# A change to a kernel

A Trainium2 kernel in raw Bass. Each change is traced through the code before it is run; then its result is given, and at the end why.

## The inputs

From the reference program:

~~~python
D_MODEL = 1024
BATCH = 1
SEQ = 128
DEPTH = 1
DEC_BATCH = 1
DEC_SEQ = 256
PAST_LEN = 128
GRID_W = 64
FOURIER_WIDTH = D_MODEL
N_FOURIER_GROUPS = 8
FOURIER_GROUP_DIM = FOURIER_WIDTH // N_FOURIER_GROUPS
N_RET_HEADS = D_MODEL // 256
RET_HEAD_DIM = 128
RET_WIDTH = N_RET_HEADS * RET_HEAD_DIM
CHUNK = 128
IN_WIDTH = FOURIER_WIDTH + 4 * RET_WIDTH + 2 * D_MODEL
N_EXPERTS = 64
N_EXPERT_GROUPS = 8
TOPK_GROUPS = 4
TOP_K = 8
EXPERT_DIM = 256
SHARED_DIM = 256
ROUTED_SCALE = 2.5
ROPE_BASE = 10000.0
EPS = 1e-6
kernel_name = 'hybrid_fnet_retention_moe_diffusion_step'
_drawn_inputs = setup_inputs
def setup_inputs(seed: int = 0) -> dict:
    key = jax.random.key(seed)
    ks = jax.random.split(key, 32)
    f32 = jnp.float32
    n = lambda i, shape, s: jax.random.normal(ks[i], shape, f32) * s
    gam = 1.0 - 2.0 ** (-5.0 - jnp.arange(N_RET_HEADS, dtype=f32))
    decay0 = jnp.log(gam) - jnp.log1p(-gam)
    st_shape = (DEC_BATCH, DEPTH, N_RET_HEADS, RET_HEAD_DIM, RET_HEAD_DIM)
    return {
        'x_prompt': n(0, (BATCH, SEQ, D_MODEL), 1.0),
        'x_sample': n(1, (DEC_BATCH, DEC_SEQ, D_MODEL), 1.0),
        'state_ret_fwd': n(2, st_shape, 0.5),
        'state_ret_bwd': n(3, st_shape, 0.5),
        'c': n(4, (DEC_BATCH, D_MODEL), 1.0),
        'c_ctx': n(5, (D_MODEL,), 1.0),
        'w_ada': n(6, (DEPTH, D_MODEL, 6 * D_MODEL), 0.5 * D_MODEL ** -0.5),
        'b_ada': n(7, (DEPTH, 6 * D_MODEL), 0.02),
        'norm1_g': 1.0 + n(8, (DEPTH, D_MODEL), 0.01),
        'norm2_g': 1.0 + n(9, (DEPTH, D_MODEL), 0.01),
        'w_in': n(10, (DEPTH, D_MODEL, IN_WIDTH), D_MODEL ** -0.5),
        'ret_decay_fwd': decay0[None] + n(11, (DEPTH, N_RET_HEADS), 0.01),
        'ret_decay_bwd': decay0[None] + n(12, (DEPTH, N_RET_HEADS), 0.01),
        'ret_gn_g': 1.0 + n(13, (DEPTH, RET_WIDTH), 0.01),
        'w_four_out': n(14, (DEPTH, FOURIER_WIDTH, D_MODEL), FOURIER_WIDTH ** -0.5),
        'w_ret_out': n(15, (DEPTH, RET_WIDTH, D_MODEL), RET_WIDTH ** -0.5),
        'w_out': n(16, (DEPTH, D_MODEL, D_MODEL), D_MODEL ** -0.5),
        'w_router': n(17, (DEPTH, D_MODEL, N_EXPERTS), D_MODEL ** -0.5),
        'router_bias': n(18, (DEPTH, N_EXPERTS), 0.01),
        'w_exp_gate': n(19, (DEPTH, N_EXPERTS, D_MODEL, EXPERT_DIM), D_MODEL ** -0.5),
        'w_exp_up': n(20, (DEPTH, N_EXPERTS, D_MODEL, EXPERT_DIM), D_MODEL ** -0.5),
        'w_exp_down': n(21, (DEPTH, N_EXPERTS, EXPERT_DIM, D_MODEL), EXPERT_DIM ** -0.5),
        'w_shared_gate': n(22, (DEPTH, D_MODEL, SHARED_DIM), D_MODEL ** -0.5),
        'w_shared_up': n(23, (DEPTH, D_MODEL, SHARED_DIM), D_MODEL ** -0.5),
        'w_shared_down': n(24, (DEPTH, SHARED_DIM, D_MODEL), SHARED_DIM ** -0.5),
        'final_norm_g': 1.0 + n(25, (D_MODEL,), 0.01),
    }
def setup_inputs(seed=0):
    import zlib
    import numpy as np
    out = dict(_drawn_inputs(seed))
    spreads = {}
    factors = {'state_ret_fwd': 5.785,
     'state_ret_bwd': 4.86,
     'norm1_g': 5.297,
     'norm2_g': 3.075,
     'ret_gn_g': 6.639,
     'final_norm_g': 5.604}
    for name, (base, spread) in spreads.items():
        noise = np.random.default_rng([zlib.crc32(name.encode()), seed]).standard_normal(out[name].shape)
        drawn = base * np.exp(spread * noise) if base else spread * noise
        out[name] = __import__('jax').numpy.asarray(drawn.astype(out[name].dtype))
    for name, factor in factors.items():
        out[name] = (out[name] * factor).astype(out[name].dtype)
    return out
~~~

## The kernel

This version passes the check below. Parts that the changes do not touch are left out, as marked.

~~~python
import numpy as np
import concourse.bass as bass
from concourse import mybir
from concourse.alu_op_type import AluOpType as ALU
from contextlib import ExitStack
F32 = mybir.dt.float32
BF16 = mybir.dt.bfloat16
I32 = mybir.dt.int32
ACT = mybir.ActivationFunctionType
AX = mybir.AxisListType
P = 128
D = 1024
KC = D // P
CTX, LAT = 128, 256
T = CTX + LAT
TT = T // P
HC, HL = CTX // 2 + 1, LAT // 2 + 1
HALF = HL + HC
H = 4
RW = H * P
G = 8
E = 64
EG = 8
TOPG = 4
ED = 256
# ... lines 26 to 38 left out
CELL = 2048
PIECE = 2 * CELL
NPIECE_SLOTS = 6
NSLOT = 4
EXPERT = 3 * CELL
# ... lines 44 to 46 left out
BANKS = 8
def constants():
# ... lines 49 to 80 left out
    at, out, n = {}, [], 0
    for k in ["ident", "cols"] + [k for k in parts if k not in ("ident", "cols")]:
        v = parts[k]
        at[k] = (n, n + v.shape[1])
# ... lines 85 to 89 left out
    return np.concatenate([np.maximum(delta, 0), np.maximum(-delta, 0)], 1).astype(np.float32)
# ... lines 91 to 99 stand in the diff
    out.extend([("cols1", "V"), ("sc10", "V")] + h1 + [("sc1t0", "V"), ("sc11", "V"), ("sc1t1", "V")])
    out.extend([("u00", "A"), ("sh10", "V"), ("sh11", "V"), ("u01", "A"), ("sh1t0", "V"), ("sh1t1", "V"), ("u02", "A"),
# ... lines 102 to 106 left out
    for n, eng in (("q", "V"), ("k", "V"), ("v", "A"), ("sw", "A")):
# ... lines 108 to 116 left out
    for t in (1, 2):
        out.extend([(f"o{t}", "V"), (f"cross_f{t}", "V"), (f"cross_b{t}", "V")])
    for m in range(KC):
# ... lines 120 to 142 stand in the diff
TURN = {}
for _n, (_name, _eng) in enumerate(TILES):
    TURN[_name] = sum(e == _eng for _, e in TILES[:_n + 1])
LAST_READ = {f"ada{i}": f"{name}{i % 2}" for name, i0 in (("sh1", 0), ("sc1", 2)) for i in (i0, i0 + 1)}
# ... lines 147 to 150 left out
def trunk_kernel(nc, A, outs, consts, dists):
    y_prompt, y_sample, new_f, new_b = outs
    ctx = ExitStack()
    with ctx:
# ... lines 155 to 157 left out
        C = sb("consts_sb", [P, NCONST])
        x = sb("x", [P, TT, D])
        hT = sb("hT", [P, KC, T])
        U = sb("U", [P, 3072])
        Fm = sb("Fm", [P, 3072])
        VG = sb("VG", [P, 3072])
        QK = sb("QK", [P, 3072])
        DT = sb("DT", [P, H, 3 * P])
        MB = sb("MB", [P, 1024])
        S0 = sb("S0", [P, 2, H, P])
        AB = sb("AB", [P, 2, 768])
        work = sb("work", [P, 1024])
        small = sb("small", [P, 320])
# ... lines 171 to 184 left out
        def sem(name):
            if name not in sems:
                sems[name] = ctx.enter_context(nc.semaphore(name))
            return sems[name]
# ... lines 189 to 191 left out
        ident = const("ident")
# ... lines 193 to 195 left out
        k_nat = U[:, 1536:3072].rearrange("p (t n) -> p t n", t=TT)
# ... lines 197 to 204 left out
        kw = AB[:, :, 0:512]
        halves_of = VG[:, 0:8 * HALF].rearrange("p (b g n) -> p b g n", b=2, g=2)
        lg = small[:, 0:8]
        pw = small[:, 8:32].rearrange("p (c h) -> p c h", c=6)
# ... lines 209 to 223 left out
        hT_scaled = Fm[:, :].rearrange("p (k t) -> p k t", k=KC)
# ... lines 225 to 236 left out
        S0f = S0[:, :, :, :].rearrange("p a h e -> p (a h e)")
# ... lines 238 to 246 left out
        parts_b = thirds(AB1[:, 512:1536]) + thirds(DTf[:, 0:1024])
        at = CONST_AT["dft_chan"][0]
        bias = C[0:1, at:at + D]
        SECTION = {
# ... lines 251 to 257 stand in the diff
        g2_rows = rows_of(U, 0)
        HN = [VG[:, 0:1024], VG[:, 1024:2048], VG[:, 2048:3072]]
        sg_w = Fm[:, 0:2048].rearrange("p (k f) -> p k f", k=KC)
        su_w = QK[:, 1024:3072].rearrange("p (k f) -> p k f", k=KC)
# ... lines 262 to 266 left out
        sg = VG[:, 0:256]
# ... lines 268 to 279 left out
        s_silu = AB1[:, 0:256]
        s_hid = [AB1[:, 256:512], AB1[:, 512:768], AB1[:, 768:1024]]
# ... lines 282 to 287 left out
        rankT = U[0:E, 2048:2048 + T]
        rankT_bf = U[0:E, 2048 + T:2048 + T + T // 2].bitcast(BF16)
        rank_f = MB[:, 768:768 + T // 2].bitcast(BF16)
        expert_f = S0f[:, 0:E]
# ... lines 292 to 297 left out
        shift = rg[:, 261:262]
        over = rg[0:E, 264:264 + NOVER]
        since, mine, rounds, ahead = [rg[0:E, 280 + n * P:280 + (n + 1) * P] for n in range(4)]
# ... lines 301 to 313 left out
        w_eu = A["w_exp_up"].rearrange("o e (p k) f -> (o e p) (k f)", p=P)
# ... lines 315 to 329 stand in the diff
                    w[:, 2 * CELL:3 * CELL].rearrange("p (j d) -> p j d", j=2))
        def emptied(eng, name):
# ... lines 332 to 338 stand in the diff
            eng.sem_inc(sem(signal), 1)
        def column(table, b):
            return table[:, b:b + 1] if isinstance(b, int) else table[:, bass.ds(b, 1)]
        def further_rounds(eng, body):
            eng.wait_ge(sem("table_ready"), 1)
# ... lines 344 to 347 left out
        def load_gate_up(sp, row, e, landed):
            w = ring[:, e * EXPERT:(e + 1) * EXPERT]
            src = (lambda a: a[row:row + P, :]) if isinstance(row, int) else (lambda a: a[bass.ds(row, P), :])
            sp.dma_start(w[:, 0:CELL], src(w_eg)).then_inc(sem(landed), 16)
            sp.dma_start(w[:, CELL:2 * CELL], src(w_eu)).then_inc(sem(landed), 16)
        def load_down(sp, row, e, landed):
            w = ring[:, e * EXPERT:(e + 1) * EXPERT]
# ... lines 355 to 363 stand in the diff
            sp.dma_start(cond[:, 1, :], A["c"].rearrange("o (p k) -> (o p) k", p=P)).then_inc(sem("cond_in"), 16)
# ... lines 365 to 377 stand in the diff
                elif name.startswith("win"):
                    i = int(name[3:])
                    sp.dma_start(dst, w_in[:, :, i * 512:(i + 1) * 512]).then_inc(landed, 16)
                elif name.startswith("four"):
                    i = int(name[4:])
                    sp.dma_start(dst, w_four[:, :, i * 512:(i + 1) * 512]).then_inc(landed, 16)
                elif name.startswith("out"):
                    i = int(name[3:])
                    sp.dma_start(dst, w_out[:, :, i * 512:(i + 1) * 512]).then_inc(landed, 16)
                else:
                    sp.dma_start(piece(name).rearrange("p (k n) -> p k n", k=H), w_ret).then_inc(landed, 16)
            computed(sp, "fo7")
            sp.dma_start(sg_w, w_sg).then_inc(sem("shared_in"), 16)
            sp.dma_start(sd_w[0], w_sd[:, 0, :]).then_inc(sem("shared_in"), 16)
            def first_expert(e, parts):
                at = e * EXPERT
# ... lines 394 to 450 left out
        def _(pool):
# ... lines 452 to 484 left out
            emptied(pool, "sc_lat3")
            pool.dma_start(wr, A["w_router"].rearrange("o (p k) e -> (o p) k e", p=P)).then_inc(sem("router_in"), 16)
# ... lines 487 to 492 stand in the diff
            store_row("sh2")
            load_columns("sh2", shift_2)
# ... lines 495 to 525 left out
        def _(pe):
            mm = nc.tensor.matmul
            turn = [0]
            def bank(name):
                n = TILE_AT[name]
                assert n == turn[0], (name, TILES[turn[0]])
                turn[0] += 1
                if n >= BANKS:
                    before, eng = TILES[n - BANKS]
                    pe.wait_ge(sem(f"emptied_{eng}"), TURN[before])
                return ps[n % BANKS]
            def done(ins):
                ins.then_inc(sem("tile_done"), 1)
# ... lines 539 to 570 left out
            def projected(tile, w, h, t):
                w = w.rearrange("p (k n) -> p k n", k=KC)
                o = bank(tile)
                for k in range(KC):
                    ins = mm(o[:, :], h[:, k, t * P:(t + 1) * P], w[:, k, :], start=(k == 0), stop=(k == KC - 1))
                done(ins)
            def features(tile, w, m, rhs, kc):
                o = bank(tile)
                for k in range(kc):
                    ins = mm(o[:, 0:T], w[:, k, m * P:(m + 1) * P], rhs[:, k, :], start=(k == 0), stop=(k == kc - 1))
# ... lines 581 to 589 stand in the diff
            row_turned("sh1", 1)
            projected("u02", win0, hT_scaled, 2)
# ... lines 592 to 649 left out
                pe.wait_ge(sem("kw_ready"), d + 1)
# ... lines 651 to 684 left out
            def row_of(name):
                _, parts, _, bias = SECTION[name]
                o = bank(f"{name}s")
                pe.wait_ge(sem(f"{name}_weighed"), 4)
                if bias is not None:
                    pe.wait_ge(sem(f"{name}_bias_in"), 16)
                for q in range(4):
                    ins = mm(o[q * 32:(q + 1) * 32, :], cols[:, 11:12].broadcast_to([P, 32]), parts[q], start=True, stop=(bias is None))
                if bias is not None:
                    for q in range(4):
                        ins = mm(o[q * 32:(q + 1) * 32, :], cols[0:1, 11:12].broadcast_to([1, 32]), bias[:, q % 2 * 512:(q % 2 + 1) * 512],
                                 start=False, stop=True)
                done(ins)
            emptied(pe, "ce3")
            for m in range(KC):
# ... lines 700 to 705 left out
                if m == 5:
                    for t in range(TT):
                        pe.wait_ge(sem("ret_ready"), t + 1)
                        o = bank(f"retT{t}")
# ... lines 710 to 735 stand in the diff
# ... lines 736 to 751 left out
            def logits_T(t):
# ... lines 753 to 759 left out
                done(ins)
            def logits(t):
# ... lines 762 to 773 stand in the diff
                o = bank(f"sd{t}{n}")
                for j in range(2):
# ... lines 776 to 790 stand in the diff
            turned_back(0)
            logits_T(0)
# ... lines 793 to 807 stand in the diff
                    k = table.shape[0]
                    ins = mm(o[i * m:(i + 1) * m, 0:rows.shape[1]], table[:, at + i:at + i + 1].broadcast_to([k, m]), rows, start=True, stop=True)
# ... lines 810 to 819 left out
            o = bank("count")
# ... lines 821 to 826 stand in the diff
            for t in range(TT):
# ... lines 828 to 852 stand in the diff
# ... lines 853 to 856 left out
            lo = bank("tokens0a")
            hi = bank("tokens0b")
# ... lines 859 to 874 stand in the diff
                if p > 2:
# ... lines 876 to 887 stand in the diff
                        ins = mm(ps[0][n * SLOTS:(n + 1) * SLOTS, :], xT[:, k, n * SLOTS:(n + 1) * SLOTS], expert(2 * s + n)[0][:, k, :, :],
                                 start=(k == 0), stop=(k == KC - 1))
# ... lines 890 to 896 stand in the diff
                    ins = nc.tensor.transpose(ps[1][:, j * P:(j + 1) * P], hid[:, j:ED:2], ident)
                ins.then_inc(sem("hidT_done"), 1)
            def down(p):
                s = p % 2
                pe.wait_ge(sem("hidT_ready"), p + 1)
# ... lines 902 to 907 stand in the diff
                            ins = mm(ps[2 + h][n * SLOTS:(n + 1) * SLOTS, :], hidT[:, j, n * SLOTS:(n + 1) * SLOTS],
# ... lines 909 to 953 left out
            def scatter(p):
# ... lines 955 to 960 stand in the diff
# ... lines 961 to 1028 left out
        def _(act):
# ... lines 1030 to 1035 left out
            def tile(name):
                act.wait_ge(sem("tile_done"), TILE_AT[name] + 1)
                return ps[TILE_AT[name] % BANKS]
# ... lines 1039 to 1041 left out
                ins.then_inc(sem("emptied_A"), 1)
# ... lines 1043 to 1057 left out
                nc.scalar.mul(hT_scaled[:, k, :], o[:, 0:T], gain_in[:, k:k + 1]).then_inc(sem("emptied_M"), 1)
            for k in range(1, KC, 2):
                act.wait_ge(sem("scale_ready"), k // 4 + 1)
                act.wait_ge(sem("emptied_M"), k // 2 + 1)
                nc.scalar.mul(hT_scaled[:, k, 0:CTX], hT_scaled[:, k, 0:CTX], scale_col[:, k, 0:1])
                nc.scalar.mul(hT_scaled[:, k, CTX:T], hT_scaled[:, k, CTX:T], scale_col[:, k, 1:2]).then_inc(sem("scaled_A"), 1)
            def projected(i, t):
                o = tile(f"u{i}{t}")
                emptied_by(nc.scalar.copy(u_nat[:, t, i * 512:(i + 1) * 512], o[:, :]), f"u{i}{t}")
# ... lines 1067 to 1098 left out
            nc.scalar.activation(DTf, DTf, ACT.Exp).then_inc(sem("decays"), 1)
            nc.scalar.activation(pw, pw, ACT.Exp).then_inc(sem("decays"), 1)
# ... lines 1101 to 1122 left out
            def squares(t):
                act.wait_ge(sem("x1_ready"), t + 1)
                nc.scalar.activation(junk[2], x[:, t, :], ACT.Square, accum_out=ssq[:, t:t + 1]).then_inc(sem("ssq2"), 1)
                act.wait_ge(sem("var2"), t + 1)
# ... lines 1127 to 1133 stand in the diff
                nc.scalar.mul(x_turn[t][:, 4:KC, :], src, rstd[:, t:t + 1]).then_inc(sem("normed2_high"), 1)
            def turned_2(t):
                o = tile(f"h2T{t}0")
                c = 0 if t == 0 else 1
                for k in range(4):
                    ins = nc.scalar.activation(hT[:, k, t * P:(t + 1) * P], o[:, k * P:(k + 1) * P], ACT.Identity,
                                               bias=shift_2[:, c, k:k + 1], scale=scale_2[:, c, k:k + 1])
# ... lines 1141 to 1147 left out
            def scores(t):
# ... lines 1149 to 1158 stand in the diff
            squares(0)
# ... lines 1160 to 1165 left out
            turned_back(0)
# ... lines 1167 to 1176 stand in the diff
            turned_back(2)
            shared_silu(2)
            shared_T(0)
            o = tile("rankT")
            nc.scalar.copy(rankT_bf, o[0:E, 0:T]).then_inc(sem("rankT_ready"), 1)
# ... lines 1182 to 1188 left out
            def silu(p):
# ... lines 1190 to 1192 left out
                nc.scalar.activation(sg, ps[0][:, 0:ED], ACT.Silu).then_inc(sem("silu_ready"), 1)
            def turned(p):
                for n in range(2):
                    act.wait_ge(sem("tokens_done"), p * 2 + (n - 1))
                    nc.scalar.copy(halves[n], ps[4 + n][:, :].rearrange("p (k s) -> p k s", k=4)).then_inc(sem("xT_ready"), 1)
# ... lines 1198 to 1238 left out
        def _(dve):
# ... lines 1240 to 1246 left out
            def tile(name):
                dve.wait_ge(sem("tile_done"), TILE_AT[name] + 1)
                return ps[TILE_AT[name] % BANKS]
            def emptied_by(ins, name):
                assert TURN[name] == turns[0] + 1, name
                turns[0] += 1
                ins.then_inc(sem("emptied_V"), 1)
            def weighed(name, j, c):
                i, parts, _, _ = SECTION[name]
                w = piece(f"ada{i + j}").rearrange("p (k n) -> p k n", k=KC)
                part = parts[2 * c + j]
                piece_landed(dve, f"ada{i + j}")
                link(v.tensor_scalar(part, w[:, 0, :], condr[:, 0, c:c + 1], None, ALU.mult))
                for k in range(1, KC):
                    ins = v.scalar_tensor_tensor(part, w[:, k, :], condr[:, k, c:c + 1], part, ALU.mult, ALU.add)
                    if k < KC - 1:
                        link(ins)
                ins.then_inc(sem(f"{name}_weighed"), 1)
            def row_of(name):
                o = tile(f"{name}s")
                if name == "g1":
# ... lines 1268 to 1275 stand in the diff
            dve.wait_ge(sem("std1"), 1)
# ... lines 1277 to 1285 left out
            def columns_of(name, j, out, base):
# ... lines 1287 to 1289 left out
                dve.wait_ge(sem("emptied_V"), turns[0])
# ... lines 1291 to 1293 left out
            dve.wait_ge(sem("emptied_V"), turns[0])
# ... lines 1295 to 1299 left out
                v.tensor_scalar(hT_scaled[:, k, :], o[:, 0:T], gain_in[:, k:k + 1], None, ALU.mult).then_inc(sem("emptied_N"), 1)
# ... lines 1301 to 1304 left out
                    dve.wait_ge(sem("emptied_N"), k // 2 + 1)
                    v.tensor_scalar(hT_scaled[:, k, 0:CTX], hT_scaled[:, k, 0:CTX], scale_col[:, k, 0:1], None, ALU.mult)
                    v.tensor_scalar(hT_scaled[:, k, CTX:T], hT_scaled[:, k, CTX:T], scale_col[:, k, 1:2], None, ALU.mult).then_inc(sem("scaled_V"), 1)
# ... lines 1308 to 1322 left out
            dve.wait_ge(sem("emptied_V"), turns[0])
# ... lines 1324 to 1343 left out
                dve.wait_ge(sem("emptied_V"), TURN[f"pos{2 * j}"])
# ... lines 1345 to 1382 left out
            v.tensor_copy(cbf[:, 0, :], const("before")).then_inc(sem("cbf_ready"), 1)
            v.memset(cbf[:, 1, :], 1.0).then_inc(sem("cbf_ready"), 1)
            v.tensor_copy(ident_bf[:, :], ident[0:E, 0:E]).then_inc(sem("cbf_ready"), 1)
            for name, nat in (("q", q_nat), ("k", k_nat)):
                for t in range(TT):
# ... lines 1388 to 1403 left out
                    emptied_by(ins, f"{name}{t}")
                    dve.wait_ge(sem("emptied_V"), turns[0])
# ... lines 1406 to 1417 stand in the diff
                                       DT[:, :, P:2 * P], ALU.mult), "sc_ctx")
# ... lines 1419 to 1424 left out
            for t in range(TT):
# ... lines 1426 to 1428 left out
                dve.wait_ge(sem("emptied_V"), turns[0])
                if t:
                    for d, name in ((0, "cross_f"), (1, "cross_b")):
# ... lines 1432 to 1434 left out
                        dve.wait_ge(sem("emptied_V"), turns[0])
# ... lines 1436 to 1450 left out
            for m in range(KC):
                o = tile(f"fo{m}")
                dve.wait_ge(sem("emptied_A"), TURN[f"gf{m}"])
                ins = v.tensor_tensor(mergedT[:, m, :], o[:, 0:T], tmpg[:, m % 2, :], ALU.mult)
                emptied_by(ins, f"fo{m}")
                if m == 5:
                    dve.wait_ge(sem("gn_in"), 16)
# ... lines 1458 to 1467 stand in the diff
                emptied_by(ins, f"ro{m}")
# ... lines 1469 to 1484 stand in the diff
                ins = v.tensor_tensor(work[:, 0:512], o[:, :], g1_rows[:, 0 if t == 0 else 1, cut], ALU.mult)
                emptied_by(ins, f"mix{t}{n}")
                dve.wait_ge(sem("emptied_V"), turns[0])
                ins = v.tensor_tensor(x[:, t, cut], x[:, t, cut], work[:, 0:512], ALU.add)
                if n:
                    ins.then_inc(sem("x1_ready"), 1)
                    dve.wait_ge(sem("x1_ready"), t + 1)
                else:
                    link(ins)
            def norm_2(t):
# ... lines 1495 to 1498 left out
# ... lines 1499 to 1505 stand in the diff
# ... lines 1506 to 1513 left out
            def turned_back(t):
                o = tile(f"back{t}1")
# ... lines 1516 to 1522 stand in the diff
# ... lines 1523 to 1526 left out
# ... lines 1527 to 1532 stand in the diff
            mixed(2, 0)
# ... lines 1534 to 1538 left out
            def choose(lo, hi):
                ts = slice(lo, hi)
                n = hi - lo
                dve.wait_ge(sem("emptied_A"), TURN[f"logits{hi - 1}"])
# ... lines 1543 to 1558 left out
                gr = rg[:, 216:240].rearrange("p (t g) -> p t g", t=TT)[:, ts, :]
# ... lines 1560 to 1574 left out
# ... lines 1575 to 1580 stand in the diff
# ... lines 1581 to 1583 left out
# ... lines 1584 to 1592 stand in the diff
# ... lines 1593 to 1601 left out
            def picks(p, k, slotT_k, o_rank, slot_col):
# ... lines 1603 to 1606 left out
                v.tensor_scalar(idx[:, k:k + 1], idx_f[:, k:k + 1], float(T), None, ALU.add).then_inc(sem("slots_ready"), 1)
                dve.wait_ge(sem("slots_ready"), p + 1)
            o = tile("rank")
            emptied_by(v.scalar_tensor_tensor(r_rank, o[:, 0:TT * E].rearrange("p (t e) -> p t e", t=TT), 1.0, r_sel, ALU.add, ALU.mult), "rank")
            dve.wait_ge(sem("emptied_V"), turns[0])
            stand_alone(dve, "rank_ready")
            cnt = rg[0:E, 256:257]
            o = tile("count")
            emptied_by(v.tensor_copy(cnt, o[0:E, 0:1]), "count")
            dve.wait_ge(sem("emptied_V"), turns[0])
            link(v.tensor_scalar(over, const("over", E), cnt, None, ALU.is_lt))
            link(v.tensor_reduce(further_n, over, AX.X, ALU.add))
            v.tensor_copy(further_bf[0:E, :], further_n).then_inc(sem("further_ready"), 1)
            shared_hidden(2)
            dve.wait_ge(sem("h2_written"), 16 * TT)
            for p in range(2):
# ... lines 1623 to 1628 stand in the diff
# ... lines 1629 to 1633 left out
            v.scalar_tensor_tensor(mine, item, end_n, since, ALU.is_lt, ALU.mult).then_inc(sem("mine_ready"), 1)
            dve.wait_ge(sem("mine_ready"), 2)
            v.scalar_tensor_tensor(rounds, item, before_n, mine, ALU.subtract, ALU.mult).then_inc(sem("mine_ready"), 1)
# ... lines 1637 to 1644 stand in the diff
            dve.wait_ge(sem("emptied_V"), turns[0])
# ... lines 1646 to 1649 left out
            link(v.tensor_copy(item_bf[:, :], ident[:, 0:2 * (DUOS + 1)]))
# ... lines 1651 to 1662 stand in the diff
            dve.wait_ge(sem("g2_rows_in"), 16)
            gate = [g2_rows[:, 0 if t == 0 else 1, :] for t in range(TT)]
            def hidden(p, k):
# ... lines 1666 to 1668 left out
                v.scalar_tensor_tensor(hid, sg, cw[:, k:k + 1], ps[0][:, ED:2 * ED], ALU.mult, ALU.mult).then_inc(sem("hid_ready"), 1)
# ... lines 1670 to 1805 left out
~~~

## The check

Each version is built for the chip and then run in the instruction-level simulator with its race detector on. The run must end, and the outputs must be finite and agree with the reference within bounds. A version can fail by a data race, a semaphore race, a deadlock, NaN or inf, wrong values, a read of memory that it has not written, or a refusal by the build. The simulator fills memory that was never written with NaN and refuses most reads of bytes that still belong to an earlier tile.

## Change 1, to the kernel above

~~~diff
--- before.py
+++ after.py
@@ -91,9 +91,12 @@
 CONST_AT = constants()[1]
 NCONST = max(b for _, b in CONST_AT.values())
 NFIRST = CONST_AT["cols"][1]
-PIECES = ["ada2", "ada3", "win0", "ada0", "ada1", "win1", "win2", "win3", "win4", "win5", "win6", "four0", "ada4", "ada5",
-          "win7", "four1", "ada8", "ada9", "win8", "ada6", "ret", "ada7", "win9", "ada10", "ada11", "out0", "out1"]
-PIECE_AT = {name: n for n, name in enumerate(PIECES)}
+PLACES = (("ada2", 0), ("ada3", 1), ("win0", 2), ("ada0", 3), ("ada1", 4), ("win1", 5), ("win2", 0), ("win3", 1), ("win4", 2),
+          ("win5", 3), ("win6", 4), ("four0", 5), ("ada4", 0), ("ada5", 1), ("win7", 2), ("four1", 3), ("ada8", 4), ("ada9", 5),
+          ("win8", 0), ("ret", 1), ("ada6", 2), ("ada7", 3), ("win9", 4), ("ada10", 5), ("out0", 0), ("ada11", 3), ("out1", 2))
+PIECES = [name for name, _ in PLACES]
+PLACE = dict(PLACES)
+HELD = {name: [n for n in PIECES[:i] if PLACE[n] == PLACE[name]] for i, name in enumerate(PIECES)}
 def psum_tiles():
     out = []
     h1 = [(f"h1T{k}", "M" if k % 2 else "N") for k in range(KC)]
@@ -120,23 +123,26 @@
         out.extend([(f"gf{m}", "A"), (f"fo{m}", "V")])
         if m == 5:
             out.extend((f"retT{t}", "V") for t in range(TT))
-        if m == 6:
+        if m == 4:
             out.append(("g1s", "V"))
     for m in range(KC):
-        out.extend([(f"gr{m}", "A"), (f"ro{m}", "V")])
-        if m in (1, 5):
-            out.append(("sc2s" if m == 1 else "sh2s", "V"))
+        out.append((f"gr{m}", "A"))
+        if m == 5:
+            out.append(("sh2s", "V"))
+        out.append((f"ro{m}", "V"))
+        if m == 1:
+            out.append(("sc2s", "V"))
     def turned(t):
         return [(f"h2T{t}0", "A"), (f"h2T{t}1", "V")]
     def back(t):
         return [(f"back{t}0", "A"), (f"back{t}1", "V")]
-    out.extend([("mix00", "V"), ("g2s", "V"), ("mix01", "V"), ("mix10", "V"), ("mix11", "V")])
+    out.extend([("mix00", "V"), ("mix01", "V"), ("mix10", "V"), ("g2s", "V"), ("mix11", "V")])
     out.extend(turned(0) + [("mix20", "V")] + turned(1) + back(0) + [("logitsT0", "A"), ("mix21", "V")])
-    out.extend(back(1) + [("logitsT1", "A"), ("sgu0", "S"), ("logits0", "A"), ("logits1", "A")] + turned(2))
-    out.extend([("logitsT2", "A"), ("sgu1", "S"), ("logits2", "A")] + back(2) + [("sgu2", "S")])
-    out.extend([("rank", "V"), ("count", "V"), ("shT0", "A"), ("rankT", "A"), ("shT1", "A"), ("slots0", "V"), ("slots1", "V"),
-                ("start", "V"), ("shT2", "A"), ("sd00", "V"), ("sd01", "V"), ("items", "V"), ("shift", "V"), ("sd10", "V"),
-                ("rank_f", "V"), ("expert_f", "V"), ("sd11", "V"), ("tokens0a", "A"), ("tokens0b", "A"), ("sd20", "V"), ("sd21", "V")])
+    out.extend(back(1) + [("logitsT1", "A"), ("sg0", "G"), ("logits0", "A"), ("logits1", "A")] + turned(2))
+    out.extend([("su0", "S"), ("logitsT2", "A"), ("sg1", "G"), ("logits2", "A"), ("su1", "S")] + back(2) + [("sg2", "G")])
+    out.extend([("rank", "V"), ("count", "V"), ("su2", "S"), ("shT0", "A"), ("rankT", "A"), ("shT1", "A"), ("shT2", "A"),
+                ("slots0", "V"), ("slots1", "V"), ("sd00", "V"), ("sd01", "V"), ("start", "V"), ("sd10", "V"), ("sd11", "V"),
+                ("items", "V"), ("shift", "V"), ("tokens0a", "A"), ("tokens0b", "A"), ("rank_f", "V"), ("expert_f", "V"), ("sd20", "V"), ("sd21", "V")])
     return out
 TILES = psum_tiles()
 TILE_AT = {name: n for n, (name, _) in enumerate(TILES)}
@@ -251,7 +257,7 @@
             "g1": (4, parts_a, MB[:, 0:512], bias),
             "sc2": (8, parts_b, MB[:, 512:1024], None),
             "sh2": (6, parts_a, MB[:, 0:512], None),
-            "g2": (10, parts_b, MB[:, 512:1024], bias),
+            "g2": (10, parts_b, S0f[:, 0:512], bias),
         }
         MOD_AT = {"g1": 0, "sc2": 1, "sh2": 2, "g2": 3}
         g1_rows = rows_of(VG, 0)
@@ -315,15 +321,10 @@
         w_ed = A["w_exp_down"].rearrange("o e (p j) d -> (o e p) (j d)", p=P)
         b_ada = A["b_ada"]
         def piece(name):
-            s = PIECE_AT[name] % NPIECE_SLOTS
+            s = PLACE[name]
             return ring[:, s * PIECE:(s + 1) * PIECE]
         def piece_landed(eng, name):
-            n = PIECE_AT[name]
-            eng.wait_ge(sem(f"piece_slot{n % NPIECE_SLOTS}"), LANDED[name])
-        LANDED, at = {}, [0] * NPIECE_SLOTS
-        for n, name in enumerate(PIECES):
-            at[n % NPIECE_SLOTS] += 16
-            LANDED[name] = at[n % NPIECE_SLOTS]
+            eng.wait_ge(sem(f"piece_slot{PLACE[name]}"), 16 * (len(HELD[name]) + 1))
         def expert(s):
             w = ring[:, s * EXPERT:(s + 1) * EXPERT]
             return (w[:, 0:2 * CELL].rearrange("p (u k f) -> p k u f", u=2, k=KC),
@@ -332,7 +333,7 @@
             eng.wait_ge(sem(f"emptied_{TILES[TILE_AT[name]][1]}"), TURN[name])
         def computed(eng, name):
             eng.wait_ge(sem("tile_done"), TILE_AT[name] + 1)
-        for name in ("tile_done", "emptied_A", "emptied_V", "emptied_S", "emptied_M", "emptied_N"):
+        for name in ("tile_done", "emptied_A", "emptied_V", "emptied_S", "emptied_G", "emptied_M", "emptied_N"):
             sem(name)
         block = ctx.enter_context(nc.Block())
         def stand_alone(eng, signal):
@@ -355,9 +356,8 @@
             src = w_ed[row:row + P, :] if isinstance(row, int) else w_ed[bass.ds(row, P), :]
             sp.dma_start(w[:, 2 * CELL:3 * CELL], src).then_inc(sem(landed), 16)
         def pieces_done(sp, lo, hi):
-            last = len(PIECES)
-            slots = range(lo // PIECE, (hi - 1) // PIECE + 1)
-            computed(sp, LAST_READ[PIECES[max(n for n in range(last) if n % NPIECE_SLOTS in slots)]])
+            for place in range(lo // PIECE, (hi - 1) // PIECE + 1):
+                computed(sp, LAST_READ[[name for name, at in PLACES if at == place][-1]])
         @block.sync
         def _(sp):
             sp.dma_start(cond[:, 0, :], A["c_ctx"].rearrange("(p k) -> p k", p=P)).then_inc(sem("cond_in"), 16)
@@ -365,13 +365,13 @@
             sp.dma_start(x[:, 0, :], A["x_prompt"][0, :, :]).then_inc(sem("x_in"), 16)
             sp.dma_start(x[:, 1:3, :], A["x_sample"][0, :, :].rearrange("(t p) d -> p t d", p=P)).then_inc(sem("x_in"), 16)
             sp.dma_start(C[:, 0:NFIRST], consts[:, 0:NFIRST]).then_inc(sem("ident_in"), 16)
-            for n, name in enumerate(PIECES):
+            for name in PIECES:
                 if name == "win1":
                     sp.dma_start(C[:, NFIRST:NCONST], consts[:, NFIRST:NCONST]).then_inc(sem("consts_in"), 16)
                 dst = piece(name).rearrange("p (k n) -> p k n", k=KC)
-                if n >= NPIECE_SLOTS:
-                    computed(sp, LAST_READ[PIECES[n - NPIECE_SLOTS]])
-                landed = sem(f"piece_slot{n % NPIECE_SLOTS}")
+                if HELD[name]:
+                    computed(sp, LAST_READ[HELD[name][-1]])
+                landed = sem(f"piece_slot{PLACE[name]}")
                 if name.startswith("ada"):
                     i = int(name[3:])
                     sp.dma_start(dst, w_ada[:, :, i * 512:(i + 1) * 512]).then_inc(landed, 16)
@@ -487,6 +487,7 @@
             pool.wait_ge(sem("states_written"), 32)
             store_row("g1")
             load_bias("g2", 5)
+            computed(pool, "retT2")
             load_rows("g1", g1_rows)
             store_row("sc2")
             load_columns("sc2", scale_2)
@@ -581,9 +582,11 @@
                 done(ins)
             win0, win1 = piece("win0"), piece("win1")
             piece_landed(pe, "win0")
-            pe.wait_ge(sem("scaled_V"), 4)
-            pe.wait_ge(sem("scaled_A"), 4)
-            projected("u00", win0, hT_scaled, 0)
+            o = bank("u00")
+            for k in range(KC):
+                pe.wait_ge(sem("scaled_A" if k % 2 else "scaled_V"), k // 2 + 1)
+                ins = mm(o[:, :], hT_scaled[:, k, 0:P], win0.rearrange("p (k n) -> p k n", k=KC)[:, k, :], start=(k == 0), stop=(k == KC - 1))
+            done(ins)
             row_sums("sh1", 0)
             projected("u01", win0, hT_scaled, 1)
             row_turned("sh1", 0)
@@ -710,26 +713,30 @@
                         for h in range(H):
                             ins = nc.tensor.transpose(o[:, h * P:(h + 1) * P], g_nat[:, t, h * P:(h + 1) * P], ident)
                         done(ins)
-                if m == 6:
+                if m == 4:
                     row_of("g1")
-            emptied(pe, "retT2")
             for m in range(KC):
                 i = m // 4
                 if m % 4 == 0:
                     piece_landed(pe, f"win{8 + i}")
+                features(f"gr{m}", piece(f"win{8 + i}").rearrange("p (k n) -> p k n", k=KC), m % 4, hT, KC)
                 if m == 0:
                     piece_landed(pe, "ret")
-                features(f"gr{m}", piece(f"win{8 + i}").rearrange("p (k n) -> p k n", k=KC), m % 4, hT, KC)
+                    emptied(pe, "retT2")
+                if m == 5:
+                    row_of("sh2")
                 features(f"ro{m}", piece("ret").rearrange("p (k n) -> p k n", k=H), m, retT, H)
-                if m in (1, 5):
-                    row_of("sc2" if m == 1 else "sh2")
-            pe.wait_ge(sem("merged"), KC)
+                if m == 1:
+                    row_of("sc2")
+            pe.wait_ge(sem("merged"), KC - 1)
             def mixed(t, parts):
                 for n in parts:
                     w = piece(f"out{n}").rearrange("p (k n) -> p k n", k=KC)
                     piece_landed(pe, f"out{n}")
                     o = bank(f"mix{t}{n}")
                     for k in range(KC):
+                        if t == 0 and n == 0 and k == KC - 1:
+                            pe.wait_ge(sem("merged"), KC)
                         ins = mm(o[:, :], mergedT[:, k, t * P:(t + 1) * P], w[:, k, :], start=(k == 0), stop=(k == KC - 1))
                     done(ins)
             def turned_2(t):
@@ -762,12 +769,11 @@
                 emptied(pe, f"logitsT{t}")
                 o = bank(f"logits{t}")
                 done(mm(o[:, 0:E], logitsT[:, t * P:(t + 1) * P], const("ident_pair"), start=True, stop=True))
-            def shared_hidden(t):
+            def shared_hidden(tile, w, t):
                 pe.wait_ge(sem("shared_in"), 64)
-                o = bank(f"sgu{t}")
-                for c, w in enumerate((sg_w, su_w)):
-                    for k in range(KC):
-                        ins = mm(o[:, c * ED:(c + 1) * ED], hT[:, k, t * P:(t + 1) * P], w[:, k, :], start=(k == 0), stop=(k == KC - 1))
+                o = bank(f"{tile}{t}")
+                for k in range(KC):
+                    ins = mm(o[:, 0:ED], hT[:, k, t * P:(t + 1) * P], w[:, k, :], start=(k == 0), stop=(k == KC - 1))
                 done(ins)
             def shared_down(t, n):
                 emptied(pe, f"shT{t}")
@@ -776,15 +782,15 @@
                     ins = mm(o[:, :], shT_sb[:, t, j, :], sd_w[j][:, n * 512:(n + 1) * 512], start=(j == 0), stop=(j == 1))
                 done(ins)
             def shared_T(t):
-                emptied(pe, f"sgu{t}")
+                emptied(pe, f"su{t}")
                 o = bank(f"shT{t}")
                 for j in range(2):
                     ins = nc.tensor.transpose(o[:, j * P:(j + 1) * P], s_hid[t][:, j:ED:2], ident)
                 done(ins)
-            mixed(0, (0,))
+            mixed(0, (0, 1))
+            mixed(1, (0,))
             row_of("g2")
-            mixed(0, (1,))
-            mixed(1, (0, 1))
+            mixed(1, (1,))
             turned_2(0)
             mixed(2, (0,))
             turned_2(1)
@@ -793,15 +799,17 @@
             mixed(2, (1,))
             turned_back(1)
             logits_T(1)
-            shared_hidden(0)
+            shared_hidden("sg", sg_w, 0)
             logits(0)
             logits(1)
             turned_2(2)
+            shared_hidden("su", su_w, 0)
             logits_T(2)
-            shared_hidden(1)
+            shared_hidden("sg", sg_w, 1)
             logits(2)
+            shared_hidden("su", su_w, 1)
             turned_back(2)
-            shared_hidden(2)
+            shared_hidden("sg", sg_w, 2)
             def spread_rows(o, table, at, n, rows):
                 m = P // n
                 for i in range(n):
@@ -821,6 +829,7 @@
             for t in range(TT):
                 ins = mm(o[0:E, 0:1], sel_bf[:, t, :], cbf[:, 1, 0:1], start=(t == 0), stop=(t == TT - 1))
             done(ins)
+            shared_hidden("su", su_w, 2)
             shared_T(0)
             pe.wait_ge(sem("rank_ready"), 1)
             o = bank("rankT")
@@ -828,25 +837,23 @@
                 ins = nc.tensor.transpose(o[0:E, t * P:(t + 1) * P], r_rank[:, t, :], ident)
             done(ins)
             shared_T(1)
-            emptied(pe, "rankT")
+            shared_T(2)
+            pe.wait_ge(sem("rankT_ready"), 1)
             slots_ring(0)
             slots_ring(1)
+            shared_down(0, 0)
+            shared_down(0, 1)
             o = bank("start")
             pe.wait_ge(sem("further_ready"), 1)
             done(mm(o[0:E, 0:1], cbf[0:E, 0, 0:E], further_bf[0:E, :], start=True, stop=True))
-            shared_T(2)
-            shared_down(0, 0)
-            shared_down(0, 1)
+            shared_down(1, 0)
+            shared_down(1, 1)
             pe.wait_ge(sem("mine_ready"), 4)
             o = bank("items")
             mm(o[0:1, 0:P], cols[0:E, 8:9], mine, start=True, stop=True)
             mm(o[0:1, P:2 * P], cols[0:E, 11:12], mine, start=True, stop=True)
             done(mm(o[0:1, 2 * P:2 * P + 1], cols[0:E, 11:12], further_n, start=True, stop=True))
             done(mm(bank("shift")[:, 0:1], ahead, cols[0:E, 11:12], start=True, stop=True))
-            shared_down(1, 0)
-            done(mm(bank("rank_f")[:, 0:T], mine, rankT, start=True, stop=True))
-            done(mm(bank("expert_f")[:, 0:E], mine, ident[0:E, 0:E], start=True, stop=True))
-            shared_down(1, 1)
             def tokens(n, lo, hi):
                 for k in range(4):
                     ins = nc.tensor.transpose(lo[:, k * P:(k + 1) * P], xg[n][:, k * P:(k + 1) * P], ident)
@@ -859,16 +866,22 @@
             pe.wait_ge(sem("gathered0"), 16)
             for ins in tokens(0, lo, hi):
                 done(ins)
+            done(mm(bank("rank_f")[:, 0:T], mine, rankT, start=True, stop=True))
+            done(mm(bank("expert_f")[:, 0:E], mine, ident[0:E, 0:E], start=True, stop=True))
             shared_down(2, 0)
             shared_down(2, 1)
+            def last_in(b):
+                emptied(pe, TILES[max(n for n in range(len(TILES)) if n % BANKS == b)][0])
             emptied(pe, "tokens0b")
-            emptied(pe, "sd21")
             gathered = 16 * (LAST // 2 + 1)
             landed = LAST // 2 + 1
             def tokens_of(p):
                 pe.wait_ge(sem(f"gathered{p % 2}"), 16 * (p // 2 + 1))
                 if p > 2:
                     pe.wait_ge(sem("summed"), 6 * (p - 2))
+                if p == 1:
+                    last_in(4)
+                    last_in(5)
                 for ins in tokens(p % 2, ps[4], ps[5]):
                     ins.then_inc(sem("tokens_done"), 1)
             def slots_of(p):
@@ -876,12 +889,16 @@
                     pe.wait_ge(sem("slot_found"), p)
                 if p > 3:
                     pe.wait_ge(sem("summed"), 6 * (p - 3))
+                if p == 2:
+                    last_in(6)
                 spread_rows(ps[6], ident_bf, 2 * p, 2, rankT_bf).then_inc(sem("slots_done"), 1)
             def gate_up(p):
                 s = p % 2
                 if p:
                     pe.wait_ge(sem("xT_ready"), 2 * p)
                     pe.wait_ge(sem("hid_ready"), p)
+                else:
+                    last_in(0)
                 pe.wait_ge(sem(f"gate_up_slot{s}"), 64 * (p // 2 + 1))
                 for k in range(KC):
                     for n in range(2):
@@ -890,7 +907,9 @@
                 ins.then_inc(sem("gate_up_done"), 1)
             def hidden_T(p):
                 pe.wait_ge(sem("hid_ready"), p + 1)
-                if not (isinstance(p, int) and p == 0):
+                if isinstance(p, int) and p == 0:
+                    last_in(1)
+                else:
                     pe.wait_ge(sem("hidT_ready"), p)
                 stand_alone(pe, "pe_passed")
                 for j in range(2):
@@ -902,6 +921,9 @@
                 pe.wait_ge(sem(f"down_slot{s}"), 32 * (p // 2 + 1))
                 if p:
                     pe.wait_ge(sem("rest_ready"), 2 * p)
+                else:
+                    last_in(2)
+                    last_in(3)
                 for h in range(2):
                     for j in range(2):
                         for n in range(2):
@@ -955,6 +977,8 @@
                 pe.wait_ge(sem("lo_ready"), 2 * (p + 1))
                 if p:
                     pe.wait_ge(sem("summed"), 6 * p)
+                else:
+                    last_in(7)
                 if p < PAIRS - 3:
                     for g in range(6):
                         if g in (1, 2):
@@ -1127,7 +1151,7 @@
                 nc.scalar.activation(rstd[:, t:t + 1], rstd[:, t:t + 1], ACT.Sqrt).then_inc(sem("std2"), 1)
                 act.wait_ge(sem("rstd2"), t + 1)
                 if t == 0:
-                    act.wait_ge(sem("g2_stored"), 16)
+                    act.wait_ge(sem("sh2_stored"), 16)
                 if t == 2:
                     computed(act, "h2T01")
                 src = x[:, t, :].rearrange("p (q k) -> p k q", k=KC)[:, 4:KC, :]
@@ -1149,10 +1173,10 @@
                 o = tile(f"logits{t}")
                 emptied_by(nc.scalar.activation(r_score[:, t, :], o[:, 0:E], ACT.Sigmoid), f"logits{t}")
             def shared_silu(t):
-                o = tile(f"sgu{t}")
+                o = tile(f"sg{t}")
                 if t:
-                    emptied(act, f"sgu{t - 1}")
-                nc.scalar.activation(s_silu, o[:, 0:ED], ACT.Silu).then_inc(sem("ssilu_ready"), 1)
+                    emptied(act, f"su{t - 1}")
+                nc.scalar.activation(s_silu, o[:, 0:ED], ACT.Silu).then_inc(sem("emptied_G"), 1)
             def shared_T(t):
                 o = tile(f"shT{t}")
                 emptied_by(nc.scalar.copy(shT_sb[:, t, :, :], o[:, 0:ED].rearrange("p (j t) -> p j t", j=2)), f"shT{t}")
@@ -1167,10 +1191,10 @@
             logits_T(0)
             turned_back(1)
             logits_T(1)
+            shared_silu(0)
             scores(0)
             scores(1)
             turned_2(2)
-            shared_silu(0)
             logits_T(2)
             shared_silu(1)
             scores(2)
@@ -1268,8 +1292,6 @@
                     dve.wait_ge(sem("states_written"), 32)
                 if name == "sh2":
                     dve.wait_ge(sem("g1_stored"), 16)
-                if name == "g2":
-                    dve.wait_ge(sem("sc2_stored"), 16)
                 emptied_by(v.tensor_copy(SECTION[name][2], o[:, :]), f"{name}s")
             dve.wait_ge(sem("ssq1"), TT)
             v.tensor_scalar(rstd, ssq, 1.0 / D, EPS, ALU.mult, ALU.add).then_inc(sem("var1"), 1)
@@ -1406,12 +1428,12 @@
                     v.tensor_tensor(nat[:, t, :], work[:, 0:512], work[:, 512:1024], ALU.add).then_inc(sem(f"{name}_rotated"), 1)
                     dve.wait_ge(sem(f"{name}_rotated"), t)
             dve.wait_ge(sem("decays"), 2)
+            for d in range(2):
+                v.tensor_tensor(kw[:, d, :].rearrange("p (h n) -> p h n", h=H), k_nat[:, 0, :].rearrange("p (h n) -> p h n", h=H),
+                                pw[:, 4 + d, :].unsqueeze(2).broadcast_to([P, H, P]), ALU.mult).then_inc(sem("kw_ready"), 1)
             for t in range(TT):
                 o = tile(f"kT{t}")
                 emptied_by(v.tensor_copy(kT[:, :, t * P:(t + 1) * P], o[:, :].rearrange("p (h t) -> p h t", h=H)), f"kT{t}")
-            for d in range(2):
-                v.tensor_tensor(kw[:, d, :].rearrange("p (h n) -> p h n", h=H), k_nat[:, 0, :].rearrange("p (h n) -> p h n", h=H),
-                                pw[:, 4 + d, :].unsqueeze(2).broadcast_to([P, H, P]), ALU.mult).then_inc(sem("kw_ready"), 1)
             dve.wait_ge(sem("kw_ready"), 2)
             o = tile("sc_ctx")
             emptied_by(v.tensor_tensor(sc_sb[:, 4, :].rearrange("p (h n) -> p h n", h=H), o[:, :].rearrange("p (h n) -> p h n", h=H),
@@ -1458,10 +1480,12 @@
                     for t in range(TT):
                         o = tile(f"retT{t}")
                         emptied_by(v.tensor_tensor(retT[:, :, t * P:(t + 1) * P], hn(o[:, :]), spread4(gn_col), ALU.mult), f"retT{t}")
-                if m == 6:
+                if m == 4:
                     row_of("g1")
                 weighed("g1" if m < 4 else "sc2", m % 4 // 2, m % 2)
             for m in range(KC):
+                if m == 5:
+                    row_of("sh2")
                 o = tile(f"ro{m}")
                 dve.wait_ge(sem("emptied_A"), TURN[f"gr{m}"])
                 ins = v.tensor_tensor(work[:, 0:T], o[:, 0:T], tmpg[:, m % 2, :], ALU.mult)
@@ -1469,16 +1493,14 @@
                 dve.wait_ge(sem("emptied_V"), turns[0])
                 v.tensor_tensor(mergedT[:, m, :], mergedT[:, m, :], work[:, 0:T], ALU.add).then_inc(sem("merged"), 1)
                 dve.wait_ge(sem("merged"), m + 1)
-                if m in (1, 5):
-                    row_of("sc2" if m == 1 else "sh2")
+                if m == 1:
+                    row_of("sc2")
                 if m < 2:
                     weighed("sh2", m, 0)
                     weighed("sh2", m, 1)
-                if m == 4:
-                    weighed("g2", 0, 0)
-                    weighed("g2", 0, 1)
                 if m in (5, 6):
-                    weighed("g2", 1, m - 5)
+                    weighed("g2", 0, m - 5)
+            weighed("g2", 1, 0)
             def mixed(t, n):
                 cut = slice(n * 512, (n + 1) * 512)
                 o = tile(f"mix{t}{n}")
@@ -1499,7 +1521,7 @@
                 v.reciprocal(r, r).then_inc(sem("rstd2"), 1)
                 dve.wait_ge(sem("rstd2"), t + 1)
                 if t == 0:
-                    dve.wait_ge(sem("g2_stored"), 16)
+                    dve.wait_ge(sem("sh2_stored"), 16)
                 if t == 2:
                     computed(dve, "h2T00")
                 src = x[:, t, :].rearrange("p (q k) -> p k q", k=KC)[:, 0:4, :]
@@ -1516,7 +1538,7 @@
                 emptied_by(v.tensor_copy(HN[t][:, 512:1024], o[:, :]), f"back{t}1")
             dve.wait_ge(sem("g1_rows_in"), 16)
             mixed(0, 0)
-            row_of("g2")
+            weighed("g2", 1, 1)
             by_k = lambda a: a.unsqueeze(1).broadcast_to([P, 2, KC])
             dve.wait_ge(sem("columns2_in"), 48)
             dve.wait_ge(sem("sc2_columns"), 16)
@@ -1527,6 +1549,7 @@
             mixed(0, 1)
             norm_2(0)
             mixed(1, 0)
+            row_of("g2")
             mixed(1, 1)
             norm_2(1)
             turned_2(0)
@@ -1575,6 +1598,7 @@
                 link(ins)
                 link(v.tensor_scalar(r_sel[:, ts, :], r_rep[:, ts, :], BIG, None, ALU.is_equal))
                 v.tensor_copy(sel_bf[:, ts, :], r_sel[:, ts, :]).then_inc(sem("sel_ready"), 1)
+            dve.wait_ge(sem("g2_stored"), 16)
             def weigh(lo, hi):
                 ts = slice(lo, hi)
                 ws, ws_r = rg[:, 728 + lo:728 + hi], rg[:, 732 + lo:732 + hi]
@@ -1584,9 +1608,9 @@
                 over = ws_r.unsqueeze(2).broadcast_to([P, hi - lo, E])
                 v.scalar_tensor_tensor(r_w[:, ts, :], r_w[:, ts, :], ROUTED_SCALE, over, ALU.mult, ALU.mult).then_inc(sem("w_ready"), 1)
             def shared_hidden(t):
-                o = tile(f"sgu{t}")
-                dve.wait_ge(sem("ssilu_ready"), t + 1)
-                v.tensor_tensor(s_hid[t], s_silu, o[:, ED:2 * ED], ALU.mult).then_inc(sem("emptied_S"), 1)
+                o = tile(f"su{t}")
+                emptied(dve, f"sg{t}")
+                v.tensor_tensor(s_hid[t], s_silu, o[:, 0:ED], ALU.mult).then_inc(sem("emptied_S"), 1)
             def shared_out(t, n):
                 o = tile(f"sd{t}{n}")
                 emptied_by(v.tensor_copy(y_sum[:, t, n, :], o[:, :]), f"sd{t}{n}")
@@ -1623,6 +1647,8 @@
                 o_rank = tile(f"slots{p}")
                 picks(p, p, slotT[:, p, :], o_rank[:, 0:T], 6)
                 emptied_by(v.memset(rg[:, 262:263], 0.0), f"slots{p}")
+            shared_out(0, 0)
+            shared_out(0, 1)
             o = tile("start")
             emptied_by(v.tensor_copy(before_n, o[0:E, 0:1]), "start")
             dve.wait_ge(sem("emptied_V"), turns[0])
@@ -1637,8 +1663,8 @@
             dve.wait_ge(sem("mine_ready"), 3)
             link(v.tensor_scalar(since, mine, float(SLOTS), None, ALU.mult))
             v.scalar_tensor_tensor(ahead, rounds, float(FSLOTS), since, ALU.mult, ALU.add).then_inc(sem("mine_ready"), 1)
-            shared_out(0, 0)
-            shared_out(0, 1)
+            shared_out(1, 0)
+            shared_out(1, 1)
             o = tile("items")
             link(v.tensor_copy(tab[0:1, 0:2 * P], o[0:1, 0:2 * P]))
             emptied_by(v.tensor_copy(total, o[0:1, 2 * P:2 * P + 1]), "items")
@@ -1651,12 +1677,10 @@
             o = tile("shift")
             emptied_by(v.tensor_copy(shift, o[:, 0:1]), "shift")
             dve.wait_ge(sem("emptied_V"), turns[0])
-            shared_out(1, 0)
             o = tile("rank_f")
             emptied_by(v.tensor_scalar(rank_f, o[:, 0:T], shift, None, ALU.subtract), "rank_f")
             o = tile("expert_f")
             emptied_by(v.tensor_copy(expert_f, o[:, 0:E]), "expert_f")
-            shared_out(1, 1)
             shared_out(2, 0)
             shared_out(2, 1)
             dve.wait_ge(sem("emptied_V"), turns[0])
~~~

### Trace

1. The diff, in order.
- `PLACES`, `PLACE` and `HELD` replace position modulo 6. The tail moves: `ret` to place 1, `ada6` 2, `ada7` 3, `win9` 4, `ada10` 5, `out0` 0, `ada11` 3, `out1` 2.
- Tile list: `g1s` after `fo4`, `sh2s` between `gr5` and `ro5`, `g2s` after `mix10`. `sgu` splits into `sg` (G) and `su` (S), and the tail is reordered.
- `g2` row staging moves from `MB[:, 512:1024]` to `S0f[:, 0:512]`.
- `piece_landed` and `pieces_done` are rewritten, and `emptied_G` is added.
- Pool: `computed(pool, "retT2")` before the g1 row load.
- PE: waits per k in `u00`, later `retT2` and `merged` waits, new tail order, `last_in(b)` in place of the `sd21` wait.
- ACT and DVE: `sh2_stored` replaces `g2_stored` in norm 2, the silu handoff changes, `kw` precedes the `kT` copies, `weighed`/`row_of` move, and a `g2_stored` wait is added.

2. Does the ring deadlock or overwrite a live piece? Place 0 is ada2, win2, ada4, win8, out0. Place 1 is ada3, win3, ada5, ret. Place 2 is win0, win4, win7, ada6, out1. Place 3 is ada0, win5, four1, ada7, ada11. Place 4 is ada1, win6, ada8, win9. Place 5 is win1, four0, ada9, ada10. SP waits for `HELD[name][-1]` before each reload. Names show the likely last tiles, although part of `LAST_READ` is left out: win8 waits g1s, ada6 waits the last win7 gate, ada7 waits fo7, win9 and ada10 wait sc2s, out0 waits the last win8 gate, ada11 and out1 wait sh2s. `sc2s` follows `ro1` and needs no win9, which is first read at `gr4`. `sh2s` at m=5 needs ada6 and ada7, both consumed by DVE at m 0 and 1. No cycle.

3. Landing values: win9 holds three predecessors, so its wait is 64. ada11 has four, so 80. Each SP load adds 16 to its place's semaphore, and the next load is issued only after the preceding reader tile. The values cannot be filled by a later piece.

4. Section rows. DVE weighs g1 at m=0..3 and takes `g1s` at m=4 before `weighed("sc2", 0, 0)`. PE issues `g1s` after `fo4`. DVE at m=5 calls `row_of("sh2")` before `tile("ro5")`, and PE issues it before `features("ro5")`. Both agree with the list. Could the g1 row load overwrite `g_nat` early, since g1 now precedes the retT transposes? `computed(pool, "retT2")` stands before `load_rows("g1", g1_rows)`, and TensorE matmuls complete in order.

5. g2: DVE writes parts 0 and 2 at m=5,6, part 1 after the loop, and part 3 after `mixed(0, 0)`. PE runs mix00, mix01, mix10, g2s, mix11. DVE runs the same evacuation sequence around `norm_2(0)`. `sc2s` was evacuated at m=1, so the old parts were already read. `weighed("g2", 1, 1)` needs ada11, whose load waits only on sh2s. The order closes.

6. Who else uses the new `S0f` staging? The printed later user is `expert_f = S0f[:, 0:E]`, written long after the new `dve.wait_ge(sem("g2_stored"), 16)`. The initial states were consumed by the retention work before mix10. The definitions of `x_turn`, `junk`, the routing tables and `parts_a` are left out, so an overlay on `S0f` or on the longer-lived `parts_b` cannot be excluded. No printed line shows one. In `MB`, rows sc2 and sh2 remain; both norm writers wait for `sh2_stored`, and Pool stores sc2 and starts its column load before storing sh2. The helper's own wait is left out.

7. First projection: at k=0 PE waits scaled_V 1, at k=1 scaled_A 1, at k=7 scaled_A 4. The writers increment once per own k in ascending order, so each value names its column. By `u01`, both are at 4. For the output projection, `merged >= 7` covers mergedT[0..6], and a wait for 8 precedes k=7 in mix00. Both halves close.

8. `kw` moved before kT. It reads `k_nat[:, 0, :]`. The last rotation iteration waits `k_rotated >= 2`, covering tile 0, and `decays >= 2` covers `pw`. It overwrites AB, whose earlier uses are left out; DVE has seen k2's tile, so every PE read issued before k2 is finished.

9. Retention transposed: `gr0` reads hT and win8, not retT. `emptied(pe, "retT2")` stands before `ro0`, the first retT reader, and gr0's bank is guarded by `bank()`.

10. Shared hidden. PE emits sg0, logits0, logits1, h2T20, h2T21, su0, logitsT2, sg1, logits2, su1, back20, back21, sg2, matching the list. ACT increments `emptied_G` on the Silu activation into `s_silu`; DVE waits for it, multiplies by the su bank and increments S. ACT's next silu waits `su{t-1}`, closing the single-buffer reuse. su2 follows count on PE, and DVE takes `shared_hidden(2)` after count.

11. Tail by relative numbers from h2T00=0: sg2 24, rank 25, count 26, su2 27, shT0 28, rankT 29, shT1 30, shT2 31, slots 32-33, sd00 34, sd01 35, start 36, sd10 37, sd11 38, items 39, shift 40, tokens 41-42, rank_f 43, expert_f 44, sd20 45, sd21 46. DVE's printed order is slots, sd00, sd01, start, sd10, sd11, items, shift, rank_f, expert_f, sd20, sd21, matching V. The bank waits are then: sd01 waits su2, sd10 waits rankT, rank_f waits sd01, sd20 waits sd10. All earlier and independent.

12. Does replacing `emptied(pe, "rankT")` expose a reader? `slots_ring` uses `rankT_bf`, whose copy increments `rankT_ready`. The fp32 `rankT` is first read by rank_f; before it, sd10's bank wait is exactly tile 29, emptied by ACT. That wait restores the missing order.

13. The removed `sd21` wait: tiles 39 to 46 are the last eight, one in each bank. Bank 0 is checked by gate_up(0), bank 1 by hidden_T(0), banks 2 and 3 by down(0), banks 4 and 5 by tokens_of(1), bank 6 by slots_of(2), bank 7 by the first scatter. The earlier tokens and slots were ordinary tiles. `emptied(pe, "tokens0b")` remains for xT. None of the eight evacuations needs a pair-loop result, so no collision or cycle appears.

14. The riskiest printed new access is rank_f reading fp32 `rankT` after its explicit wait was removed; sd10's bank wait closes it. The residual risk is an unseen alias of `S0f` or `parts_b`. With no fault established, the forecast is a pass.

Verdict before the run: it passes the check (chance of passing: 75 in 100).

### Result

The version passed the check. It also gave the right result on a Trainium2 chip.

## Why change 1 passed

A near version failed with a data race:

~~~text
RaceCondition: Single-core race (core 0)
READ(small) without proper synchronization with prior op WRITE(small) which is Activation instruction #49, but this READ is only synchronized with Activation instructions through #47.
Prior Instruction I-5361 : ACT Activation out=[dt.float32@small_set+8:[[320, 128], [1, 24]]] in=[dt.float32@small_set+8:[[320, 128], [1, 24]], 0, 1, 0] func=ActivationFunctionType.Exp  update:S[decays]++1
Current Instruction I-6446 : DVE TensorTensor wait:S[k_rotated]>=2 out=[dt.float32@AB_set:[[1536, 128], [1, 512]]] in=[dt.float32@U_set+1536:[[3072, 128], [1, 512]], dt.float32@small_set+24:[[320, 128], [1, 4], [0, 128]]] op=AluOpType.mult  update:S[kw_ready]++1
~~~

From that version to this one (the hunks that bear on the fault; 8 others are left out):

~~~diff
--- before.py
+++ after.py
@@ -1428,8 +1428,8 @@
                     v.tensor_tensor(nat[:, t, :], work[:, 0:512], work[:, 512:1024], ALU.add).then_inc(sem(f"{name}_rotated"), 1)
                     dve.wait_ge(sem(f"{name}_rotated"), t)
+            dve.wait_ge(sem("decays"), 2)
             for d in range(2):
                 v.tensor_tensor(kw[:, d, :].rearrange("p (h n) -> p h n", h=H), k_nat[:, 0, :].rearrange("p (h n) -> p h n", h=H),
                                 pw[:, 4 + d, :].unsqueeze(2).broadcast_to([P, H, P]), ALU.mult).then_inc(sem("kw_ready"), 1)
-            dve.wait_ge(sem("decays"), 2)
             for t in range(TT):
                 o = tile(f"kT{t}")
~~~

The most delicate move is the two `kw` multiplies, now ahead of the `kT` copies. They read `pw[:, 4 + d, :]`, which ACT fills in place with the second of two `Exp` activations, each adding one to `decays`. `dve.wait_ge(sem("decays"), 2)` still stands in front of the multiplies, so both increments must have arrived. In the kernel before the change the same wait stood ahead of the `kT` copies, and hence ahead of `kw`.

The near version put the multiplies above that wait. Its message names exactly this pair: I-5361 is the `Exp` over `small_set+8`, 24 wide, and I-6446 is the multiply reading `small_set+24`. Since `pw` starts at 8 with four columns per row, row 4 starts at 8 + 16 = 24. The only wait on I-6446, `k_rotated>=2`, counts DVE's own rotations, and DVE was synchronized with ACT only through #47 while the writer is #49. The rule comes from the message and the code: a cross-engine read needs a wait that covers the writer. The Trainium skill's overview agrees that engines synchronize only through semaphores.

The near version also differed in 8 other hunks, which are left out here; the message points only at the `Exp` and the `kw` multiply.

The trace in hindsight. The forecast was right. Step 8 decided it: "`decays >= 2` covers `pw`". The bank distances in step 11 recount correctly, 37 - 8 = 29 for `rankT` among them. Step 6 is false in "No printed line shows one": `s_hid` is `AB1[:, 256:512]`, `AB1[:, 512:768]` and `AB1[:, 768:1024]`, and the last two lie inside `parts_b`'s `AB1[:, 512:1536]`. DVE writes them only after its `row_of("g2")` has waited for `g2s`, so the overlap is safe. Step 1 is loose in "The tail moves": counted modulo 6 in the old list, `ada7`, `win9`, `ada10` and `out1` already had places 3, 4, 5 and 2, and only `ret`, `ada6`, `out0` and `ada11` change place. The `LAST_READ` entries in step 2 and the `S0f` doubt in steps 6 and 14 rested on left-out lines; the pass settles that doubt for the simulator, and the chip result was right too.

To carry over. When a consumer is moved earlier on its engine, check that the wait for every operand written by another engine moves with it, small per-partition tables included; a wait on the consumer's own engine covers none of them.
